# A change to a kernel

A Trainium2 kernel in raw Bass. Each change is traced through the code before it is run; then its result is given, and at the end why.

## The inputs

From the reference program:

~~~python
D_MODEL = 1024
BATCH = 1
SEQ = 1024
DEPTH = 2
DEC_BATCH = 8
DEC_SEQ = 4
PAST_LEN = 4096
PAGE_SIZE = 128
N_MIXERS = 2
HEAD_DIM = 64
A_HEADS = 12
A_KV_HEADS = 4
A_GROUP = A_HEADS // A_KV_HEADS
WINDOW = 128
BLOCK = 128
W_BUF = min(WINDOW, PAST_LEN)
B_WIDTH = 768
B_GROUPS = 4
B_GROUP_DIM = B_WIDTH // B_GROUPS
CHUNK = 128
X_HEADS = 4
X_WIDTH = X_HEADS * HEAD_DIM
N_MEM = 256
D_FF = 2816
CONV_W = 3
N_A = (DEPTH + 1) // 2
N_B = DEPTH // 2
A_Q = A_HEADS * HEAD_DIM
A_KV = A_KV_HEADS * HEAD_DIM
A_IN = A_Q + 2 * A_KV + X_WIDTH
A_OUT = A_Q + X_WIDTH
B_IN = 2 * B_WIDTH + X_WIDTH
B_OUT = B_WIDTH + X_WIDTH
EPS = 1e-6
NEG = -1e30
kernel_name = 'swa_sink_gmlp_chunk_memattn_convffn_step'
~~~

The reference program's inputs, by name, type and shape:

~~~text
x_prompt: float32 [1, 1024, 1024]
x_sample: float32 [8, 4, 1024]
cache_win_k: float32 [1, 8, 128, 4, 64]
cache_win_v: float32 [1, 8, 128, 4, 64]
cache_mem_k: float32 [2, 8, 256, 4, 64]
cache_mem_v: float32 [2, 8, 256, 4, 64]
state_conv: float32 [2, 8, 2, 2816]
mem_prompt: float32 [1, 256, 1024]
norm1_g: float32 [2, 1024]
norm2_g: float32 [2, 1024]
mem_norm_g: float32 [2, 1024]
w_in_a: float32 [1, 1024, 1536]
q_norm_a: float32 [1, 64]
k_norm_a: float32 [1, 64]
sinks_a: float32 [1, 12]
w_out_a: float32 [1, 1024, 1024]
w_in_b: float32 [1, 1024, 1792]
v_norm_b: float32 [1, 768]
w_s_b: float32 [1, 4, 128, 128]
b_s_b: float32 [1, 4, 128]
w_out_b: float32 [1, 1024, 1024]
w_mem_kv: float32 [2, 1024, 512]
xq_norm: float32 [2, 64]
xk_norm: float32 [2, 64]
w_ffn_in: float32 [2, 1024, 5632]
conv_w: float32 [2, 3, 2816]
conv_b: float32 [2, 2816]
w_down: float32 [2, 2816, 1024]
~~~

## The kernel

This version passes the check below. Parts that the changes do not touch are left out, as marked.

~~~python
from contextlib import ExitStack
import concourse.bass as bass
from concourse import mybir
F32 = mybir.dt.float32
F32R = mybir.dt.float32r
ACT = mybir.ActivationFunctionType
ALU = mybir.AluOpType
AX = mybir.AxisListType.X
P = 128
D_MODEL = 1024
KD = D_MODEL // P
SEQ = 1024
DEC_BATCH = 8
DEC_SEQ = 4
TS = DEC_BATCH * DEC_SEQ
T = TS + SEQ
NCH = 3
CH = T // NCH
BLOCK = 128
NB = SEQ // BLOCK
HD = 64
A_KV = 4
N_MEM = 256
# ... lines 24 to 56 left out
MEM_AT = {(6, 2): 2, (7, 0): 5, (7, 2): 3, (8, 0): 6}
SETS_AT = {9: [(0, 4), (1, 0), (1, 4), (2, 0), (2, 4), (3, 0)], 10: [(0, 4), (1, 0), (1, 4), (2, 0), (2, 4), (3, 0)],
           11: [(2, 4), (3, 0)]}
def set_at(u, c, k):
    at = SETS_AT.get(u, [])
    return 6 * (u - 9) + at.index((c, k)) if (c, k) in at else None
def piece(e):
    return e // KD, e % KD
FRONT = [("in", 0), ("in", 1)]
for _u in range(2, IN_A):
    FRONT.append(("in", _u))
    if _u < 6:
        FRONT += [("mem", 2 * (_u - 2)), ("mem", 2 * (_u - 2) + 1)]
X_LANDS = [0, 2, 4, 8, 16]
FRONT_RB = [6, 7, 5]
NORM_BANK = [6, 7, 5]
MEANS_AFTER = [1, 2, 9]
def mean_bank(u, c):
    return 6 + c if c < 2 else 3 * ((u + 1) % 2) + 2
FRONT_X = [(0, 0), (1, 0), (0, 1), (1, 1), (0, 2), (1, 2)]
def item_pairs(layer):
    out = [("mem", p, 2 * b) for p in range(2) for b in range(NB // 2)]
    if layer == 0:
        out += [("swa", q, 2 * b) for q in range(6) for b in range(NB // 2)]
    return out
def item(layer, n):
    kind, q, b = item_pairs(layer)[n // 2]
    return kind, q, b + n % 2
def down_bank(q, last):
    return (3 + (q + 1) % 5) if not last else [0, 1, 2, 6, 7][q] if q < 5 else 3 + q % 5
SAMPLE_AT = (8, 0)
PE_STEPS = ({0: ("window scores", 0, 0), 1: ("window scores", 0, 1), 2: ("window scores", 1, 0), 3: ("window scores", 1, 1),
             4: ("window scores", 2, 0), 5: ("window scores", 2, 1), 6: ("memory scores", 0, 0), 7: ("memory scores", 0, 1),
             8: ("memory scores", 1, 0), 9: ("memory scores", 1, 1), 12: ("window turn",), 13: ("new turn",),
             14: ("memory turn",), 15: ("window values", 0), 16: ("window values", 1), 17: ("window values", 2),
             18: ("memory values", 0), 19: ("memory values", 1), 20: ("first outputs",), 22: ("last outputs",)},
            {0: ("all memory scores",), 3: ("memory turn",), 4: ("all memory values",), 5: ("last outputs",)})
ACT_STEPS = ({7: ("window exp", 0), 8: ("window exp", 2), 10: ("memory exp",), 12: ("window turn",), 13: ("new turn",),
              14: ("memory turn",), 16: ("window values",), 19: ("memory values",)},
             {1: ("memory exp",), 3: ("memory turn",), 4: ("memory values",)})
DVE_STEPS = ({1: ("window bias", 0), 2: ("memory queries", 0), 3: ("window bias", 1), 4: ("memory queries", 1),
              5: ("window bias", 2), 6: ("window top",), 9: ("memory top",), 10: ("window sums",), 11: ("memory sums",),
              20: ("outputs", 0), 21: ("outputs", 2), 22: ("outputs", 4), 23: ("outputs", 6)},
             {0: ("memory top",), 2: ("memory sums",), 5: ("outputs", 6)})
POOL_STEPS = ({10: ("window norm",), 11: ("memory norm",)}, {2: ("memory norm",)})
AHEAD = 2
# ... lines 103 to 108 stand in the diff
    return k if k < 6 else mem_tile(layer, k - 6)
def hybrid_step(nc, d, o, slopes):
    ctx = ExitStack()
    with ctx:
        cursor = [(nc.sbuf_base + 31) // 32 * 32]
        def size(shape):
            n = 4
            for s in shape[1:]:
                n *= s
            return (n + 31) // 32 * 32
        def put(name, shape, dt=F32):
            t = nc.alloc_sbuf_tensor_at(name, shape, dt, offset=cursor[0])
            cursor[0] += size(shape)
            return t
        def sem(name):
            return ctx.enter_context(nc.semaphore(name))
        x = put("x", [P, KD, T])
        raw = put("raw", [P, 2, D_MODEL])
        w_hi = put("w_hi", [P, 2, D_MODEL], F32R)
        w_lo = put("w_lo", [P, 2, D_MODEL], F32R)
        ident = put("ident", [P, P])
        sel = put("sel", [P, NSEL, 32])
        gain = put("gain", [P, 6, KD])
        hgain = put("hgain", [P, 6])
        qgain = put("qgain", [P, 3])
        vgain = put("vgain", [P, 6])
        cols = put("cols", [P, 8])
        sink_p = put("sink_p", [P, 12])
        sink_s = put("sink_s", [P, 3])
        nsink_p = put("nsink_p", [P, 12])
        nsink_s = put("nsink_s", [P, 3])
        conv_c = put("conv_c", [P, 2, NF, 4])
        state_at = cursor[0]
        state_in = put("state_in", [P, NF, 16])
        state_out_at = cursor[0]
        state_out = put("state_out", [P, NF, 18])
        state_end = cursor[0]
        cursor[0] = state_at
        halves_a = put("halves_a", [P, P])
        ones_a = put("ones_a", [P, P])
        assert cursor[0] <= state_out_at
        cursor[0] = state_end
        mem_k = put("mem_k", [P, 4, N_MEM])
        mem_v = put("mem_v", [P, 2, 2, 256])
        h_at = cursor[0]
        h_hi = put("h_hi", [P, KD, T], F32R)
# ... lines 155 to 209 left out
        s_raw = put("s_raw", [P, 2, 2, 258])
# ... lines 211 to 219 left out
        assert cursor[0] <= keep_at
        cursor[0] = keep_at
        ws_t = put("ws_t", [P, 4, P])
        ws4 = put("ws4", [TS, 4, TS])
        bb = put("bb", [P, 6, P])
        bb4 = put("bb4", [P, 6, TS])
        gate_at = cursor[0]
        z_sq1 = put("z_sq1", [P, 2, T])
        cursor[0] = gate_at + 32
        vn_tok = put("vn_tok", [P, 2, 768])
        mixed = put("mixed", [P, 2, 6 * P])
        end_gate = cursor[0]
        cursor[0] = gate_at
        p_t1 = put("p_t1", [P, 2, 2 * 2 * P])
        s_exp1 = put("s_exp1", [P, RING, 2, 258])
        assert size([P, 2, 2 * 2 * P]) + size([P, 2, 258]) <= 32 + size([P, 2, 768])
        end_b = max(cursor[0], end_gate)
        cursor[0] = end_b
        stat1 = put("stat1", [P, 4, 3, 2])
        s_stat1 = put("s_stat1", [P, 6, 4])
        end_b = cursor[0]
        cursor[0] = r_at
        d_hi = put("d_hi", [P, 2, D_MODEL], F32R)
        d_lo = put("d_lo", [P, 2, D_MODEL], F32R)
        g_hi = put("g_hi", [P, 2, T], F32R)
        g_lo = put("g_lo", [P, 2, T], F32R)
        a_buf = put("a_buf", [P, 2, 48 + 2 + SEQ])
        c_buf = put("c_buf", [P, 2, T])
        g_f = put("g_f", [P, T])
        assert cursor[0] <= keep_at - size([P, NSEL, P])
        top = nc.sbuf_usable_end // 32 * 32
        cursor[0] = top - (2 * size([P, T]) + size([P, 4, CH]) + 2 * size([P, CH]))
        assert cursor[0] >= mix_at, (cursor[0], mix_at)
        ssq = put("ssq", [P, T])
        sq_ring = put("sq_ring", [P, 4, CH])
        assert hole_at >= mix_at + size([P, 2, T]) and hole_end <= cursor[0]
        root = put("root", [96, CH])
        rstd_at = cursor[0]
        rstd = put("rstd", [96, CH])
        after_rstd = cursor[0]
        cursor[0] = rstd_at
        rstd_lo = put("rstd_lo", [96, CH], F32R)
        cursor[0] = after_rstd
        rb_at = cursor[0]
        assert stat_at >= rb_at and hole_end <= rstd_at - size([96, CH])
        rb = put("rb", [P, T])
# ... lines 266 to 271 stand in the diff
        consts2 = sem("sel_t_landed")
        gain_landed = sem("gain_landed")
        x_landed = [sem(f"x_landed{j}") for j in range(len(X_LANDS))]
        mem_landed = sem("mem_landed")
        state_landed = sem("state_landed")
        raw_landed = [sem(f"raw_landed{s}") for s in range(2)]
        hi_cut = sem("hi_cut")
        prepped = sem("units_prepared")
        proj = sem("chunks_projected")
        freed = [sem(f"chunks_taken{s}") for s in range(2)]
        squared = sem("squares_written")
        squared_x = sem("x_squares_written")
        added_x = sem("x_squares_added")
        first_landed, first_hi, first_lo = sem("first_half_landed"), sem("first_half_high"), sem("first_half_low")
        first_scaled = sem("first_units_scaled")
        ssq_added = sem("squares_added")
        ssq_sum = sem("square_sums")
        rooted = sem("roots_written")
        recip = sem("rstd_written")
        ones_made = sem("ones_made")
        sel_cut, z_hi = sem("sel_t_rounded"), sem("z_rstd_high_part")
        spread = sem("rstd_spread")
        rb_taken = sem("rstd_of_tokens_written")
        h_cut = sem("h_high_parts")
        h_ready = sem("h_low_parts")
        outs = sem("outputs_written")
        state_stored = sem("conv_state_written")
        neg = sem("constants_derived")
        v_stored = sem("window_v_stored")
        n_out = [0]
        mem_sqd, mem_add, mem_st, mem_root, mem_rs = (sem(f"mem_{n}") for n in
            ("squared", "squares_added", "stat", "root", "rstd"))
        mem_hc, mem_hr = (sem(f"mem_h_{n}") for n in ("high", "ready"))
        mem_rbt, mem_stored = sem("mem_rstd_of_tokens_written"), sem("mem_v_stored")
        mem_kn, mem_vt = sem("mem_k_normed"), sem("mem_v_turned")
        mem_vd = sem("mem_v_taken")
        mem_ksq = sem("mem_k_squared")
        mem_proj, mem_taken = sem("mem_projected"), sem("mem_projections_taken")
        mx = []
        gate_names = ("gate_in", "masked", "gate_turned", "gate_taken", "gate_mixed", "gate_biased", "gate_mult",
                      "gelud", "z_sq_added")
        local_names = ("z_spread", "turned", "turned_taken", "s_keys", "bias_made", "sink_put", "s_biased")
        for l in range(2):
            names = ("z_sq", "z_stat", "z_root", "z_rstd", "z_spread", "z_normed", "turned", "turned_taken",
                     "caches", "qpad_zeroed", "qpad_filled", "s_scores", "s_biased", "s_max", "s_exped", "s_recip",
                     "s_normed", "s_turned", "s_turned_taken", "ppad_zeroed", "s_pv", "s_o_taken", "s_o_turned", "s_pv_taken",
                     "s_keys", "scored", "bias_made", "sink_put", "ready", "exped", "recip",
# ... lines 319 to 392 left out
        def _(pool):
# ... lines 394 to 408 left out
            def low_pairs(n0, pairs):
                with pool.Fori(0, pairs) as i:
# ... lines 411 to 447 left out
            for l in range(2):
# ... lines 449 to 459 left out
                def normalise(n):
                    kind, q, b = item(l, n)
                    w0 = BLOCK if kind == "swa" and b == 0 else 0
                    pool.wait_ge(m["recip"], n + 1)
                    for half in range(2):
                        v = se[:, n % RING, half, w0:256]
# ... lines 466 to 480 left out
                for it, (kind, q, b) in enumerate(item_pairs(l)):
# ... lines 482 to 491 left out
                    if kind == "swa" and b == 0 and 1 <= q < 5:
                        pool.wait_ge(m["ready"], 2 * it)
# ... lines 494 to 514 left out
        def _(pe):
# ... lines 516 to 570 left out
            def mem_unit(n, r, u):
                l, bank = r // 4, 3 * ((u + 1) % 2) + r % 2
# ... lines 573 to 576 left out
                products(ps[:, bank, 0:N_MEM], lambda k: w_hi[:, n % 2, k * P:(k + 1) * P],
# ... lines 578 to 658 left out
            def sample_step(l, step, a=0, b=0):
# ... lines 660 to 667 left out
                if step == "window scores":
# ... lines 669 to 682 left out
                if step == "memory scores":
# ... lines 684 to 689 left out
                if step == "all memory scores":
# ... lines 691 to 716 left out
                def window_values(j, at):
                    out = ps[:, 7, at:at + 256]
# ... lines 719 to 757 left out
                m = mx[1]
                tiles = [("s", 0)] + [("p", b) for b in range(NB)]
                pe.wait_ge(m["masked"], 2)
                pe.wait_ge(freed[0], 3 * ((R_INB + IN_B) // 2))
                for n in range(NB + 2):
                    if n < 2:
                        pe.wait_ge(m["z_normed"], 24)
                    if n < NB + 1:
                        kind, b = tiles[n]
                        w = TS if kind == "s" else BLOCK
                        t0 = 0 if kind == "s" else TS + b * BLOCK
                        if n >= 2:
                            pe.wait_ge(m["gate_taken"], n - 1)
                        out = banks(6 * (n % 2), 2, 768)
                        for t in range(6):
                            mm = pe.transpose(out[0:w, t * P:(t + 1) * P], z[:, 6 + t, t0:t0 + w], ident[:, :])
                        mm.then_inc(m["gate_turned"], 1)
                    if n >= 1:
                        q = n - 1
                        kind, b = tiles[q]
                        w = TS if kind == "s" else BLOCK
                        pe.wait_ge(m["gate_taken"], q + 1)
                        if q >= 2:
                            pe.wait_ge(m["gate_biased"], q - 1)
                        if q == 0:
                            pe.wait_ge(freed[1], 3 * ((R_INB + IN_B) // 2))
                        if q == NB:
                            first_scores()
                        out = banks(4 - 2 * (q % 2), 2, 768)
                        ww = ws4 if kind == "s" else ws_t
                        for t in range(6):
                            for half in range(2):
                                grp = (2 * t + half) // 3
                                f0 = t * P + 64 * half
                                if (2 * t) // 3 == (2 * t + 1) // 3:
                                    if half == 0:
                                        mm = pe.matmul(out[:, t * P:t * P + w], vn_tok[0:w, q % 2, f0:f0 + P],
                                                       ww[:, grp, :], start=True, stop=True)
                                else:
                                    mm = pe.matmul(out[64 * half:64 * half + 64, t * P:t * P + w],
                                                   vn_tok[0:w, q % 2, f0:f0 + 64], ww[:, grp, :], start=True, stop=True)
                        mm.then_inc(m["gate_mixed"], 1)
            def prompt_attention(l):
                m = mx[l]
                pairs = item_pairs(l)
                se, pt = (s_exp, p_t) if l == 0 else (s_exp1, p_t1)
# ... lines 804 to 816 stand in the diff
                            else:
                                w0, w1 = 0, 256
                                keys = mem_k[rows, 2 * l + q, :]
                            tile = q if kind == "swa" else mem_tile(l, q)
                            mm = pe.matmul(out[:, w0:w1], z[rows, tile, q0 + 64 * part:q0 + 64 * part + 64], keys,
                                           start=True, stop=True)
                    mm.then_inc(m["scored"], 1)
                def first_outputs():
                    pe.wait_ge(prepped, (S_OUTA, S_OUTB)[l] + 1)
                    pe.wait_ge(m["exped"], 2 * M)
                    pe.wait_ge(freed[0], 3 * ((R_OUTA, R_OUTB)[l] // 2))
                    chunk(0, 0, 0, CUT_ORDER[l][0:AHEAD],
                          lambda k: pe.wait_ge(m["o_done"], CUT_ORDER[l].index(k) + 1), last=False)
                def turn(n):
                    kind, q, b = item(l, n)
                    pe.wait_ge(m["normed"], n + 1)
                    if n == 0 and l == 0:
                        pe.wait_ge(m["turned_taken"], 2)
                    if n == 0 and l == 1:
                        pe.wait_ge(m["gate_biased"], NB + 1)
                    if n >= 2 and n % 2 == 0:
                        pe.wait_ge(m["pturned_taken"], n)
                    for kc in range(1 if kind == "swa" and b == 0 else 0, 2):
                        for half in range(2):
                            at = (n % 2) * 256 + (kc * 2 + half) * 64
                            for part in range(2):
                                rows = slice(64 * part, 64 * part + 64)
                                mm = pe.transpose(ps[:, 4 + part, at:at + 64],
                                                  se[rows, n % RING, half, kc * P:(kc + 1) * P], ident[rows, rows])
                    mm.then_inc(m["pturned"], 1)
                def values(n):
                    kind, q, b = item(l, n)
                    pe.wait_ge(m["pturned_taken"], n + 1)
                    if n % 2 == 0 and n >= 2:
                        pe.wait_ge(m["o_taken"], n // 2)
                    kc0 = 1 if kind == "swa" and b == 0 else 0
                    for kc in range(kc0, 2):
                        for half in range(2):
                            if kind == "swa":
                                g = 2 * (q // 3) + half
                                vals = v_tok[:, b - 1 + kc, g * HD:(g + 1) * HD]
                            else:
                                vals = mem_v[:, l, kc, (2 * q + half) * HD:(2 * q + half + 1) * HD]
                            at = (kc * 2 + half) * P
                            o0 = (n % 2) * P
                            mm = pe.matmul(ps[64 * half:64 * half + 64, 6, o0:o0 + P], vals, pt[:, n % 2, at:at + P],
                                           start=(kc == kc0), stop=(kc == 1))
                    if n % 2 == 1:
                        mm.then_inc(m["pv"], 1)
                def turn_values(q):
                    bank = 4 + q if q < 2 else 7
                    if q >= 2:
                        pe.wait_ge(m["turned_taken"], q + 2)
                    for b in (2 * q, 2 * q + 1):
                        for t in range(2):
                            at = ((b % 2) * 2 + t) * P
                            mm = pe.transpose(ps[:, bank, at:at + P], z[:, 10 + t, TS + b * BLOCK:TS + (b + 1) * BLOCK],
                                              ident[:, :])
                    mm.then_inc(m["turned"], 1)
                def turn_sample_rows():
                    pe.wait_ge(m["z_normed"], 30)
                    for t in range(2):
                        pe.transpose(ps[0:TS, 7, t * P:(t + 1) * P], z[:, 6 + t, 0:TS], ident[:, :])
                    for t in range(2):
                        mm = pe.transpose(ps[0:TS, 7, (2 + t) * P:(3 + t) * P], z[:, 10 + t, 0:TS], ident[:, :])
                    mm.then_inc(m["turned"], 1)
                if l == 0:
                    pe.wait_ge(mem_vd, 2)
                    pe.wait_ge(freed[0], 3 * ((R_INA + IN_A) // 2))
                    pe.wait_ge(freed[1], 3 * ((R_INA + IN_A) // 2))
                    scores(0)
                    scores(1)
                    z_set(14)
                    turn_values(0)
                    turn_values(1)
                    scores(2)
                    scores(3)
                if l == 1:
                    gate(lambda: scores(0))
                    pe.wait_ge(m["gate_biased"], NB)
                for it in range(0 if l == 1 else 2, M + 2):
                    if l == 0 and it == 2:
                        turn(0)
                        turn(1)
                    turns_first = 3 <= it < 10 or (l == 1 and it == 2)
                    if turns_first:
                        turn(2 * (it - 2))
# ... lines 904 to 915 stand in the diff
                    if it >= 2:
                        values(2 * (it - 2))
                        values(2 * (it - 2) + 1)
                    if l == 0 and it == 2:
                        turn_sample_rows()
                    if l == 0 and it in (3, 4):
                        turn_values(it - 1)
                    if l == 1:
                        sample_step(l, *step_of(PE_STEPS, l, it))
            for l in range(2):
                m = mx[l]
                s0, r0, nu = (S_INA, R_INA, IN_A) if l == 0 else (S_INB, R_INB, IN_B)
                tiles = stat_tiles(l)
                if l == 0:
                    warm_up()
                    front()
                    for n, (kind, q) in enumerate(FRONT):
                        if n >= 2 and kind == "in":
                            def after(c):
                                if q == 2 and c == 0:
                                    x_square_sums()
                                if q == 2 and c == 1:
                                    front_spreads()
                                if q == 2 and c == 2:
                                    mem_stat()
                                for idx in STAT_AT.get((q, c), []):
                                    if idx == 8:
                                        pe.wait_ge(m["z_normed"], 24)
                                    mixer_stats(l, m, idx, idx in (0, 8), idx in (7, 9))
                                if (q, c) in MEM_AT:
                                    memory_step(MEM_AT[q, c])
                                if c == 2 and set_at(q, 3, 0) is not None:
                                    z_set(set_at(q, 3, 0))
                            def inside(c, k):
                                if set_at(q, c, k) is not None:
                                    z_set(set_at(q, c, k))
                            def early(c):
                                if 3 <= q <= 6 and c < 2:
                                    pe.wait_ge(mem_taken, 2 * (q - 3) + c + 1)
                            unit(n, q // 2, q % 2, early=early, after=after, ws=n % 2, inside=inside)
                        elif n >= 2:
                            mem_unit(n, q, 2 + q // 2)
                else:
                    first_units(2 * l, s0, r0 // 2)
                    mixer_means(0, 1, r0 + 1)
                    for u in range(2, nu):
# ... lines 962 to 1032 left out
        def _(act):
# ... lines 1034 to 1152 left out
            def sample_step(l, step, a=0):
                m = mx[l]
                ss = s_stat if l == 0 else s_stat1
                def spread_batches(at, n, src):
                    dst = sp_pad[:, at:at + n, :].rearrange("p j (c u r) -> p (j c) u r", c=4, u=4)
# ... lines 1158 to 1191 left out
            def prompt_attention(l):
                m = mx[l]
                se, pt, st = (s_exp, p_t, stat) if l == 0 else (s_exp1, p_t1, stat1)
                M = len(item_pairs(l))
                def exps(n):
                    kind, q, b = item(l, n)
                    act.wait_ge(m["ready"], n + 1)
# ... lines 1199 to 1204 left out
                    w0 = BLOCK if kind == "swa" and b == 0 else 0
                    for half in range(2):
                        if kind == "swa":
                            dst, src, sign = se[:, n % RING, half, w0:257], s_raw[:, n % 2, half, w0:257], -1.0
# ... lines 1209 to 1212 left out
                    ins.then_inc(m["exped"], 1)
                def take(n):
                    kind, q, b = item(l, n)
                    b0 = 2 if kind == "swa" and b == 0 else 0
# ... lines 1217 to 1222 left out
                    at = (n % 2) * 256
                    scopy(pt[:, n % 2, b0 * P:4 * P].rearrange("p (b r k) -> p r b k", r=2, k=64),
                          ps[:, 4:6, at + 64 * b0:at + 256].rearrange("p r (b k) -> p r b k", k=64)) \
# ... lines 1226 to 1251 left out
                for it in range(0 if l == 1 else 2, M + 2):
# ... lines 1253 to 1255 left out
                    if it < M:
# ... lines 1257 to 1265 left out
                    if it >= M:
                        for e in range(4 * (it - M), min(4 * (it - M) + 4, 7)):
# ... lines 1268 to 1359 left out
            for l in range(2):
# ... lines 1361 to 1367 left out
                for n, (kind, u) in enumerate(FRONT if l == 0 else [("in", v) for v in range(IN_B)]):
# ... lines 1369 to 1380 left out
                    if kind == "mem":
# ... lines 1382 to 1473 left out
        def _(dve):
# ... lines 1475 to 1478 left out
                cs = slice(c * CH, (c + 1) * CH)
                dve.wait_ge(h_cut, KD * NCH * w + e + 1)
                STT(out=h_lo[:, k, cs], in0=x[:, k, cs], scalar=gain[:, g_i, k:k + 1], in1=h_hi[:, k, cs].bitcast(F32),
                    op0=ALU.mult, op1=ALU.subtract).then_inc(h_ready, 1)
            def norm_rstd(w):
                if w == 0:
                    dve.wait_ge(rooted, 1)
                    dve.reciprocal(rstd[:, :], root[:, :]).then_inc(recip, 1)
                    return
                for c in range(NCH):
                    cs = slice(c * CH, (c + 1) * CH)
                    dve.wait_ge(rooted, NCH * (w - 1) + c + 2)
                    dve.reciprocal(rb[:, cs], rb[:, cs]).then_inc(rb_taken, 1)
            def low_of_mem(l):
                for k in range(KD):
                    dve.wait_ge(mem_hc, KD * l + k + 1)
                    STT(out=hm_lo[:, k, :], in0=mem_x[:, k, :], scalar=gain[:, 4 + l, k:k + 1],
                        in1=hm_hi[:, k, :].bitcast(F32), op0=ALU.mult, op1=ALU.subtract).then_inc(mem_hr, 1)
            def add_mem_squares(ks):
                for k in ks:
                    dve.wait_ge(mem_sqd, k + 1)
                    if k >= 2:
                        dve.wait_ge(mem_add, k - 1)
                    TT(mem_ssq[:, :], mem_ssq[:, :], mem_sq[:, k % 2, :], ALU.add).then_inc(mem_add, 1)
            def mem_rstd_of_tokens():
                dve.wait_ge(mem_root, 1)
                dve.reciprocal(mem_rb[:, :], mem_rb[:, :]).then_inc(mem_rbt, 1)
            def take_mem(r):
                l, q, u = r // 4, r % 4, 2 + r // 2
                dve.wait_ge(mem_rbt, 1)
                dve.wait_ge(mem_proj, r + 1)
                dst = mem_k if q < 2 else mv_t
                TT(dst[:, 2 * l + q % 2, :], ps[:, 3 * ((u + 1) % 2) + r % 2, 0:N_MEM], mem_rb[:, :], ALU.mult) \
                    .then_inc(mem_taken, 1)
            def low_front(n):
                dve.wait_ge(hi_cut, n + 1)
                TT(w_lo[:, n % 2], raw[:, n % 2], w_hi[:, n % 2].bitcast(F32), ALU.subtract).then_inc(prepped, 1)
            def take_first(q):
                u, c = FRONT_X[q]
                dve.wait_ge(proj, q + 1)
                dve.tensor_copy(z_sq[:, u, c * CH:(c + 1) * CH], ps[:, 3 * u + c, 0:CH]).then_inc(freed[u], 1)
            def first_half(u):
                half = slice(0, D_MODEL // 2)
                dve.wait_ge(first_hi, u + 1)
                TT(w_lo[:, u, half], raw[:, u, half], w_hi[:, u, half].bitcast(F32), ALU.subtract).then_inc(first_lo, 1)
            def second_half(u):
# ... lines 1525 to 1530 stand in the diff
                if e == 2:
                    second_half(0)
                if e == KD:
                    first_half(1)
                    second_half(1)
                if e in X_LANDS:
                    dve.wait_ge(x_landed[X_LANDS.index(e)], 16)
                low_of_h(0, e)
            def add_x_squares(ks):
                for k in ks:
                    dve.wait_ge(squared_x, k + 1)
                    if k >= 2:
                        dve.wait_ge(added_x, k - 1)
                    TT(x_sq[0][:, 0, :], x_sq[0][:, 0, :], x_sq[k // 4][:, k % 4, :], ALU.add).then_inc(added_x, 1)
            take_first(0)
            take_first(1)
            add_x_squares(range(1, 4))
            take_first(2)
            take_first(3)
            add_x_squares(range(4, 6))
            low_front(2)
            add_x_squares(range(6, 7))
            take_first(4)
            add_x_squares(range(7, 8))
            add_mem_squares(range(1, 5))
            take_first(5)
            norm_rstd(0)
            add_mem_squares(range(5, KD))
            dve.wait_ge(consts, 16 * NCONST)
            TSC(nsink_p[:, :], sink_p[:, :], -1.0, None, ALU.mult).then_inc(neg, 1)
            TSC(nsink_s[:, :], sink_s[:, :], -1.0, None, ALU.mult).then_inc(neg, 1)
            TSC(qgain[:, 0:1], hgain[:, 0:1], HD ** -0.5, None, ALU.mult).then_inc(neg, 1)
            TSC(qgain[:, 1:3], hgain[:, 2:4], HD ** -0.5, None, ALU.mult).then_inc(neg, 1)
            def memory_step(u):
                dve.wait_ge(mem_root, u)
                two = slice(2 * (u - 2), 2 * (u - 2) + 2)
                dve.reciprocal(mk_sq[:, two, :], mk_sq[:, two, :]).then_inc(mem_rs, 1)
                dve.wait_ge(mem_rs, u - 1)
                for t in range(2 * (u - 2), 2 * (u - 2) + 2):
                    STT(out=mem_k[:, t, :], in0=mem_k[:, t, :], scalar=hgain[:, 4 + t // 2:5 + t // 2],
                        in1=mk_sq[:, t, :], op0=ALU.mult, op1=ALU.mult).then_inc(mem_kn, 1)
            def fill(l, pad, tile, both=(0, 1)):
                m = mx[l]
                qv = q_pad[:, pad].rearrange("p i (c u r) -> p i c u r", c=4, u=4)
                for i in both:
                    for half in range(2):
                        rows = slice(64 * half, 64 * half + 64)
                        at = (2 * i + half) * DEC_SEQ
                        ins = dve.tensor_copy(qv[rows, i, :, 0:4:3, at:at + DEC_SEQ],
                                              z[rows, tile(i), 0:TS].rearrange("p (c b t) -> p c b t", c=4, b=2))
                return ins
            def sample_step(l, step, a=0):
# ... lines 1583 to 1613 left out
                if step == "outputs":
                    dve.wait_ge(m["s_o_turned"], 1 if l == 1 or a < 4 else 2)
                    out = ps[:, 7, :].rearrange("p (t b r) -> p t b r", t=4, b=DEC_BATCH)
                    for t in (a, a + 1):
                        i = t // 3 if t < 6 else t - 6
                        for half in range(2):
                            rows = slice(64 * half, 64 * half + 64)
                            at = (2 * i + half) * DEC_SEQ
                            ins = dve.tensor_copy(z[rows, out_tile(l, t), 0:TS].rearrange("p (b t) -> p b t", b=DEC_BATCH),
                                                  out[rows, t % 4, :, at:at + DEC_SEQ])
# ... lines 1624 to 1628 left out
                g_c = qgain[:, 0:1] if q < 18 else hgain[:, 1:2] if q < 24 else qgain[:, 1:2]
                dve.wait_ge(m["z_spread"], 2 * j + 2)
                zz = z[:, :, :].rearrange("p t n -> p (t n)")[:, q * CH:(q + 2) * CH] \
                    .rearrange("p (a n) -> p a n", a=2)
                STT(out=zz, in0=zz, scalar=g_c, in1=ps[:, 6:8, 0:CH], op0=ALU.mult, op1=ALU.mult) \
                    .then_inc(m["z_normed"], 2)
            def z_rstd_parts(j):
                m = mx[0]
                dve.wait_ge(m["z_root"], j + 1)
                dve.reciprocal(rstd[:, :], root[:, :]).then_inc(z_hi, 1)
                dve.wait_ge(z_hi, 2 * j + 1)
                dve.tensor_copy(rstd_hi[:, :], rstd[:, :]).then_inc(z_hi, 1)
                dve.wait_ge(z_hi, 2 * j + 2)
                TT(rstd_lo[:, :], rstd[:, :], rstd_hi[:, :].bitcast(F32), ALU.subtract).then_inc(m["z_rstd"], 1)
            def prompt_attention(l):
                m = mx[l]
                pairs = item_pairs(l)
                st = stat if l == 0 else stat1
                M = len(pairs)
                def sample_queries(j):
                    if j == 0:
                        for i in range(2):
                            ins = dve.tensor_copy(s_k[:, i, :, BLOCK:KEYS_S],
                                                  z[:, 6 + i, 0:TS][:, None, :].to_broadcast([P, DEC_BATCH, TS]))
                        ins.then_inc(m["s_keys"], 1)
                        dve.wait_ge(m["qpad_zeroed"], 1)
                    ins = fill(0, j, lambda i: 3 * i + j)
                    if j == 2:
                        ins.then_inc(m["qpad_filled"], 1)
                def top(n):
                    kind, q, b = item(l, n)
                    s4 = n % 4
                    if n >= 4:
                        dve.wait_ge(m["normed"], n - 3)
                    if kind == "swa":
                        i, j = q // 3, q % 3
                        if n >= 2:
                            dve.wait_ge(m["exped"], n - 1)
                        if b < 2:
                            dve.tensor_copy(s_raw[:, n % 2, :, 256:257],
                                            nsink_p[:, 6 * i + j:6 * i + j + 4:3].rearrange("p (h o) -> p h o", o=1)) \
                                .then_inc(m["sink_put"], 1)
                        if b == 0:
                            dve.wait_ge(m["bias_made"], 2 * q + 2)
                        dve.wait_ge(m["scored"], n + 1)
                        w0 = BLOCK if b == 0 else 0
# ... lines 1675 to 1681 stand in the diff
                            dve.wait_ge(m["sink_put"], 2 * q + b + 1)
                        ins.then_inc(m["ready"], 1)
                    else:
                        dve.wait_ge(m["scored"], n + 1)
                        src = ps[:, 2 * (n % 2):2 * (n % 2) + 2, 0:256]
                        dve.tensor_reduce(st[:, s4, 0, :], src, AX, ALU.max, negate=True).then_inc(m["ready"], 1)
                def scale(n):
                    dve.wait_ge(m["exped"], n + 1)
                    dve.reciprocal(st[:, n % 4, 2, :], st[:, n % 4, 1, :]).then_inc(m["recip"], 1)
                def out(p):
                    kind, q, b = pairs[p]
                    t0 = TS + b * BLOCK
                    dve.wait_ge(m["pv"], p + 1)
                    dve.tensor_copy(z[:, q if kind == "swa" else mem_tile(l, q), t0:t0 + 2 * BLOCK],
                                    ps[:, 6, 0:2 * BLOCK]).then_inc(m["o_taken"], 1)
                def low(e):
                    c, k = e // KD, CUT_ORDER[l][e % KD]
                    cs = slice(c * CH, (c + 1) * CH)
                    dve.wait_ge(m["o_cut"], e + 1)
                    TT(h_lo[:, k, cs], z[:, out_tile(l, k), cs], h_hi[:, k, cs].bitcast(F32), ALU.subtract) \
                        .then_inc(m["o_done"], 1)
                def gate():
                    def bias(q, w):
                        mv = mixed[:, (q + 1) % 2, :].rearrange("p (t n) -> p t n", t=6)[:, :, 0:w]
                        dve.wait_ge(m["gate_mixed"], q + 1)
                        if q >= 2:
                            dve.wait_ge(m["gate_mult"], q - 1)
                        src = banks(4 - 2 * (q % 2), 2, 768).rearrange("p (t n) -> p t n", t=6)[:, :, 0:w]
                        TT(mv, src, (bb4 if q == 0 else bb)[:, :, :], ALU.add).then_inc(m["gate_biased"], 1)
                    def multiply(q, w):
                        t0 = 0 if q == 0 else TS + (q - 1) * BLOCK
                        mv = mixed[:, (q + 1) % 2, :].rearrange("p (t n) -> p t n", t=6)[:, :, 0:w]
                        dve.wait_ge(m["gate_biased"], q + 1)
                        zz = z[:, 0:6, t0:t0 + w]
                        TT(zz, mv, zz, ALU.mult).then_inc(m["gate_mult"], 1)
                    dve.wait_ge(m["gate_in"], 16 * 4)
                    dve.wait_ge(m["gelud"], 12)
                    for q in range(NB + 1):
                        w = TS if q == 0 else BLOCK
                        if q == NB // 2:
                            dve.wait_ge(m["qpad_zeroed"], 1)
                            fill(1, 0, lambda i: 12 + i).then_inc(m["qpad_filled"], 1)
                        if q == NB:
                            top(0)
                        bias(q, w)
                        if q == NB:
# ... lines 1728 to 1740 left out
                for it in range(0 if l == 1 else 2, M + 3):
                    if 1 <= it <= M:
# ... lines 1743 to 1745 left out
                    if it < M and (l == 0 or it > 0):
                        top(2 * it)
                    if 1 <= it <= M:
                        scale(2 * it - 1)
                    if it < M and (l == 0 or it > 0):
# ... lines 1751 to 1754 left out
                    if it >= M:
                        for e in range(4 * (it - M), min(4 * (it - M) + 4, 7)):
# ... lines 1757 to 1759 left out
            def ffn(l):
# ... lines 1761 to 1798 left out
                def take(f, r, s, wide):
                    ab = a_buf[:, s]
                    for c in range(NCH):
# ... lines 1802 to 1808 left out
                        else:
                            at = 50 + c * CH - TS
                            ins = TT(ab[:, at:at + CH], ps[:, c, 0:CH], rb[:, c * CH:(c + 1) * CH], ALU.mult)
# ... lines 1812 to 1866 left out
            for l in range(2):
# ... lines 1868 to 1878 left out
                for n, (kind, u) in enumerate(FRONT if l == 0 else [("in", v) for v in range(IN_B)]):
                    if kind == "mem":
# ... lines 1881 to 1963 left out
def kernel(**inputs):
# ... lines 1965 to 2037 left out
    pairs = lambda v: v.reshape(v.shape[:-2] + (2, P))
    arrays = {
# ... lines 2040 to 2048 left out
        "s_k": pairs(a["cache_win_k"][0]).transpose(3, 2, 0, 1),
        "s_v": a["cache_win_v"][0].reshape(DEC_BATCH, BLOCK, 256).transpose(1, 0, 2),
        "s_mk": pairs(a["cache_mem_k"]).transpose(0, 4, 3, 1, 2),
# ... lines 2052 to 2075 left out
    mem = lambda v: np.stack([rows(v[:, 2 * l:2 * l + 2]) for l in range(2)]).reshape(2, 1, N_MEM, 4, HD)
    state = g["state"].transpose(0, 3, 2, 1).reshape(2, 18, D_FF)
    outs = (
# ... lines 2079 to 2081 left out
        mem(g["mem_k"]), mem(g["mem_v"]),
# ... lines 2083 to 2088 left out
~~~

## The check

Each version is built for the chip and then run in the instruction-level simulator with its race detector on. The run must end, and the outputs must be finite and agree with the reference within bounds. A version can fail by a data race, a semaphore race, a deadlock, NaN or inf, wrong values, a read of memory that it has not written, or a refusal by the build. The simulator fills memory that was never written with NaN and refuses most reads of bytes that still belong to an earlier tile.

## Change 1, to the kernel above

~~~diff
--- before.py
+++ after.py
@@ -103,6 +103,8 @@
 CUT_ORDER = ([6, 7, 0, 1, 2, 3, 4, 5], [0, 1, 2, 3, 4, 5, 6, 7])
 def step_of(steps, layer, it):
     return steps[layer].get(it - SAMPLE_AT[layer], (None,))
+def score_at(kind, n):
+    return (2 * (n % 2), 0) if kind == "mem" else (2 * (n // 2 % 2), 256 * (n % 2))
 def mem_tile(layer, p):
     return (8 if layer == 0 else 12) + p
 def out_tile(layer, k):
@@ -266,6 +268,9 @@
         assert mix_at + size([P, 2, T]) <= rb_at and gate_at + size([P, 2, T]) <= rb_at
         assert end_a <= top and end_b <= top, (end_a, end_b, top)
         ps = ctx.enter_context(nc.psum_tensor("ps", [P, 8, 512], F32))
+        def score_out(kind, n, half):
+            bank, at = score_at(kind, n)
+            return ps[:, bank + half, at:at + 256]
         def banks(b, n, width):
             return ps[:, b:b + n, :].rearrange("p b n -> p (b n)")[:, 0:width]
         consts = sem("consts_landed")
@@ -804,13 +809,18 @@
                 M = len(pairs)
                 def scores(n):
                     kind, q, b = item(l, n)
-                    if n >= 2:
-                        pe.wait_ge(m["ready"] if item(l, n - 2)[0] == "swa" else m["exped"], n - 1)
+                    if kind == "mem" and n >= 2:
+                        pe.wait_ge(m["exped"], n - 1)
+                    if kind == "swa" and n % 2 == 0:
+                        if item(l, n - 4)[0] == "mem":
+                            pe.wait_ge(m["exped"], n - 1 if n == 16 else n - 2)
+                        else:
+                            pe.wait_ge(m["ready"], n - 2)
                     q0 = TS + b * BLOCK
                     for part in range(2):
                         for half in range(2):
                             rows, lanes = slice(64 * half, 64 * half + 64), slice(64 * part, 64 * part + 64)
-                            out = ps[lanes, 2 * (n % 2) + half]
+                            out = score_out(kind, n, half)[lanes]
                             if kind == "swa":
                                 w0, w1 = max(BLOCK if b == 0 else 0, 64 * part), 192 + 64 * part
                                 keys = z[rows, 6 + q // 3, q0 - BLOCK + w0:q0 - BLOCK + w1]
@@ -904,12 +914,14 @@
                         turn(2 * (it - 2) + 1)
                     if it < M and (l == 0 or it > 0):
                         scores(2 * it)
+                    if it < M and pairs[it][0] == "swa":
+                        scores(2 * it + 1)
                     if it >= 2 and (l == 1 or it > 2) and not turns_first:
                         turn(2 * (it - 2))
                         turn(2 * (it - 2) + 1)
                     if it == M + 1:
                         first_outputs()
-                    if it < M:
+                    if it < M and pairs[it][0] == "mem":
                         scores(2 * it + 1)
                     if l == 0:
                         sample_step(l, *step_of(PE_STEPS, l, it))
@@ -1525,6 +1537,7 @@
                 half = slice(D_MODEL // 2, D_MODEL)
                 dve.wait_ge(hi_cut, u + 1)
                 TT(w_lo[:, u, half], raw[:, u, half], w_hi[:, u, half].bitcast(F32), ALU.subtract).then_inc(prepped, 1)
+            dve.memset(ps[:, 0:4, CH:512], 0.0)
             first_half(0)
             dve.wait_ge(gain_landed, 16)
             for e in range(KD * NCH):
@@ -1675,7 +1688,7 @@
                         for half in range(2):
                             head = 6 * i + 3 * half + j
                             ins = dve.tensor_tensor_reduce(
-                                out=s_raw[:, n % 2, half, w0:256], in0=ps[:, 2 * (n % 2) + half, w0:256],
+                                out=s_raw[:, n % 2, half, w0:256], in0=score_out(kind, n, half)[:, w0:256],
                                 in1=bias[:, q % 2, half, w0:256], scale=-1.0, scalar=nsink_p[:, head:head + 1],
                                 op0=ALU.add, op1=ALU.min, accum_out=st[:, s4, 0, half:half + 1])
                         if b < 2:
~~~

### Trace

1. The hunks in order.
 - `score_at`: "mem" item n keeps bank pair 2*(n%2), column 0. "swa" item n takes bank pair 2*(n//2%2), column 256*(n%2).
 - `score_out(kind, n, half)`: the view `ps[:, bank+half, at:at+256]`.
 - `scores` on PE: new waits on `exped` and `ready`, and a new output view.
 - PE loop: for "swa" pairs `scores(2*it+1)` moves in front of the turns; for "mem" pairs it stays behind.
 - DVE prologue: `dve.memset(ps[:, 0:4, CH:512], 0.0)`, banks 0 to 3, columns 352 to 511 (CH = 1056/3 = 352), with no semaphore.
 - DVE `top`, swa branch: `in0` moves to `score_out`. The mem branch still reads `ps[:, 2*(n%2):2*(n%2)+2, 0:256]`.

2. Item numbering. `item_pairs(0)` has 2*4 = 8 mem pairs (items 0 to 15) and 6*4 = 24 swa pairs (items 16 to 63), so M = 32. Layer 1 has only 8 mem pairs. Swa items therefore begin at n = 16, in layer 0 alone. `n - 4` is at least 12, so `item(l, n-4)` is never negative.

3. Which items share a bank. For n = 16, 17: n//2 = 8, banks 0 and 1, columns 0 to 255 and 256 to 511. For n = 18, 19: n//2 = 9, banks 2 and 3. For n = 20, 21: banks 0 and 1 again. Mem items 14 and 15 hold banks 0,1 and 2,3.

4. PE waits at the change of kind. For n = 16, item 12 is mem, so PE waits `exped` >= 15, meaning items 0 to 14 are exponentiated. Item 14 was the last in banks 0,1, and that is covered. For n = 18, item 14 is mem, so PE waits `exped` >= 16, meaning item 15 is finished; banks 2,3 are free. For n = 20, item 16 is swa: PE waits `ready` >= 18, so tops 0 to 17 are done and banks 0,1 are read out. Odd n has no wait. n = 17 writes the same banks as n = 16 and their last readers are already covered. For n = 62, `ready` >= 60 covers tops 0 to 59, and banks 2,3 last held items 58, 59. Closed, provided `top` is the sole reader of swa scores. The act line prints `src` = `s_raw` for swa, so exp does not read PSUM there.

5. Bank conflict between PE and DVE inside a pair. Does DVE read bank 0 for item 16 while PE writes bank 0 for item 17? `top(16)` waits `dve.wait_ge(m["scored"], n + 1)` = 17, which the last matmul of `scores(16)` raises. PE then issues `scores(17)` at once with no wait, into bank 0 columns 256 to 511 and bank 1 likewise. The Trainium skill's PSUM page says any two engines on one bank and quadrant at the same time raise `PSUM_COLLISION`, even at disjoint columns. DVE waits only for 17, not 18. The printed `top` keeps the wait at `n + 1`, and no hunk changes it.

6. Can some other wait on DVE hold `top(16)` until `scored` reaches 18? The waits in `top(16)` are `normed` >= 13, `exped` >= 15, `bias_made` >= 2 (b = 0 for pair 8, q = 0), and `scored` >= 17. None is raised by `scores(17)`. In the DVE loop, `top(2*it)` at it = 8 is followed by `scale(2*it-1)` and left-out lines, then presumably `top(2*it+1)`. Before it stand left-out lines 1743 to 1745, which follow `if 1 <= it <= M:`; by the pattern they scale item 2*it-2, which needs `exped`.

7. Does timing make the overlap reachable? On PE, `scores(16)` issues four matmuls. Then `scores(17)` follows directly: four more matmuls of 128 or so columns, in banks 0 and 1. DVE, if already waiting on `scored` >= 17, starts its `tensor_tensor_reduce` over `ps[:, 0, 128:256]` (b = 0, w0 = 128) within that window. For n = 18 the read covers `ps[:, 2, 0:256]`, while `scores(19)` writes `ps[lanes, 2, 256+w0 : 256+w1]`. All lanes 0 to 63 and 64 to 127 are touched by both, so quadrants coincide. Nothing orders the pair.

8. Does the other direction conflict too? `top(17)` reads banks 0,1 and `scores(18)` writes banks 2,3, so that pair is disjoint. `scores(20)` waits for `ready` >= 18. Only the inside-pair overlap is open: 24 swa pairs, each with one exposed `top(even)` against `scores(odd)`.

9. Unwritten score columns. For b > 0, part 0 writes w0..w1 = 0 to 192 and part 1 writes 64 to 256, while `top` reads 0 to 256 in all lanes. The corners, 192 to 255 of part 0 and 0 to 63 of part 1, must hold finite older data. At the new columns 256 to 511 the corners are 448 to 511 and 256 to 319. Columns 256 to 319 lie below CH = 352, so projections of width CH had written them; 448 to 511 are covered by the memset over 352 to 511. For b = 0, w0 = 128: part 0 writes 128 to 192 and part 1 128 to 256, so the corner 192 to 255 is again inherited. This closes the purpose of the memset.

10. Is the memset legal and ordered? It is fp32 into PSUM from VectorE, which the skill's PSUM page allows; the 3-D view keeps partitions in dim 0. It touches banks 0 to 3, while PE at the same moment runs `warm_up()`, whose lines are left out, and `front()`, whose first projections go to banks 3*u+c. DVE program order puts the memset before `first_half(0)`, which raises `first_lo`; PE's use of `first_lo` is in left-out lines. If `warm_up` writes banks 0 to 3, the two are unordered, but the printed lines do not show its bank.

11. Deadlock check for the reordering. PE at it = 10 runs `scores(20)`, waiting `ready` >= 18, before `turn(16)`. `ready` 18 comes from `top(17)`, which needs `normed` >= 14 (item 13), `exped` >= 16 and `scored` >= 18, all raised before. `turn(16)` comes later. At it = 9, `scores(18)` waits `exped` >= 16, which needs item 15's `top`, already scored at it = 7. No cycle appears.

12. Semaphores: `scored` still goes up once per item in order n, since `scores(2*it)` precedes `scores(2*it+1)`; no count changes.

13. Weighing. The deadlock, the waits of step 4 and the corners of step 9 close. What stays open is the same-bank access of PE writing item 17 while DVE reads item 16, since `top(16)` waits only for `scored` >= 17; it recurs on all 24 swa pairs. The columns are disjoint, so values stay right unless the check judges by bank, and the skill makes the bank the unit of conflict. The forecast is a PSUM bank conflict reported as a data race, with the unordered memset as a lesser candidate of the same kind.

Verdict before the run: it fails with a data race (chance of passing: 22 in 100).

### Result

The version failed with a data race.

~~~text
PsumBankConflict: PSUM bank conflict (core 0): DVE READ(ps) and the earlier PE WRITE(ps) both use PSUM bank 0, partitions 0-31, and nothing orders them: the earlier instruction is PE instruction #1427 and engine DVE is only synchronized with PE instructions through #1426.
Prior Instruction I-2587 :  PE Matmult out=[dt.float32@ps_set+256:[[4096, 64], [1, 192]]] in=[dt.float32@z_80_set+6368:[[14784, 64], [1, 192]], dt.float32@z_80_set+160:[[14784, 64], [1, 64]]] start_tensor_calc=True stop_tensor_calc=True tile_size=(64, 64) tile_position=(0, 0) 
Current Instruction I-11426 : DVE TENSOR_TENSOR_REDUCE_ADD_MIN wait:S[scored0]>=17 out=[dt.float32@s_raw_101_set+128:[[1032, 128], [1, 128]], dt.float32@stat_106_set:[[24, 128], [1, 1]]] in=[dt.float32@ps_set+128:[[4096, 128], [1, 128]], dt.float32@bias_102_set+128:[[1024, 128], [1, 128]], dt.float32@nsink_p_62_set:[[12, 128], [1, 1]], -1] isa_opcode=174 verify=True op_name=TENSOR_TENSOR_REDUCE_ADD_MIN rd1_en=True subdim=0 shape=CustomDveShape.TTSS imm2=0.0 row=1 perf_max=0 stateful=False 
~~~

## Trying a fix

Step 5 found it: `wait:S[scored0]>=17` is `top(16)` reading `ps_set+128` in bank 0, while PE #1427, at `ps_set+256`, is the first matmul of `scores(17)`. The repair must make even swa tops wait for both items; `scores(17)` has no wait of its own.

~~~diff
--- before.py
+++ after.py
@@ -1684,5 +1684,5 @@
                         if b == 0:
                             dve.wait_ge(m["bias_made"], 2 * q + 2)
-                        dve.wait_ge(m["scored"], n + 1)
+                        dve.wait_ge(m["scored"], n - n % 2 + 2)
                         w0 = BLOCK if b == 0 else 0
                         for half in range(2):
~~~

`top(16)` and `top(17)` both wait for `scored` >= 18, and so on for every swa pair; PE then next writes their banks behind `ready` >= 18. No cycle appears: `scores(17)` follows `scores(16)` with no wait, in front of the turns, and the last target is 64, which `scores(63)` reaches. The remaining risk is a hidden fault in inherited corners or a left-out reader. The memset raised no report before this one, so passing is likely. Chance of passing: 86 in 100.

The patched version passed the check.

The run confirms that with the memset, the packed columns and the early odd scores kept, the check reports no race, deadlock or wrong value; the patched version was not run on a chip. The patch cures the fault, giving up the overlap of an even swa `top` with the odd item's matmuls. The forecast's "in front of the turns" is false for `scores(17)`: at `it` = 8 `turns_first` puts `turn(12)` and `turn(13)` first. Its "must make even swa tops wait for both items" is too strong: a wait in `scores(n)`, for odd swa n, until `ready` >= n would also order each pair (not run).

## Why change 1 failed

The deciding rule is on the Trainium skill's PSUM page: two engines may not use one PSUM bank in one 32-partition quadrant at the same time, even at disjoint columns. Before the change, `2 * (n % 2)` gave the two items of a pair different banks, and `scores(n)` waited for the last reader of item n - 2. On a chip, where the accesses overlap in time, that page reports `PSUM_COLLISION` and wrong data (not run).

The trace in hindsight. The forecast was right, by the right cause. Step 5 decided it, setting `scored` 17 against the unguarded `scores(17)`.

Step 1 is false at "moves in front of the turns" for `it` = 8 and 9, where `turns_first` has the turns ahead of both scores. Step 6's list of the waits in `top(16)` leaves out `sink_put` >= 1; that wait stands behind the reads and DVE raises the count itself, so it orders nothing against `scores(17)`.

Step 7 is false at "four more matmuls of 128 or so columns": item 17 has b = 1, so each covers 192. Step 13 is false at "The columns are disjoint, so values stay right unless the check judges by bank": the PSUM page says colliding reads mostly return wrong data at disjoint columns too.

Step 6 rested on left-out DVE lines, but the message confirms that no other wait ordered the pair. Step 10's doubt about the memset and `warm_up` also rested on left-out lines; the patched version keeps the memset and passes, so the check finds no conflict there.

To carry over. When two engines use one PSUM bank and share a 32-partition quadrant of it, reads and disjoint columns included, check that a wait orders the two accesses. For two items packed into one bank, either the reader of the first waits until the second item's matmuls are done, or those matmuls wait for the reader.
